# A change to a kernel

A Trainium2 kernel in raw Bass for eight cores. Each change is traced through the code before it is run; then its result is given, and at the end why.

## The inputs

From the reference program:

~~~python
D_MODEL = 1024
BATCH = 8
SEQ = 2048
DEPTH = 2
DEC_BATCH = 128
DEC_SEQ = 8
PAST_LEN = 2048
PAGE_SIZE = 128
N_A = DEPTH // 2
N_B = DEPTH - N_A
MIX_WIDTH = D_MODEL
TOK_WIDTH = MIX_WIDTH // 2
MEM_WIDTH = MIX_WIDTH - TOK_WIDTH
POOL_WINDOWS = (2, 4, 8, 16)
N_POOL_GROUPS = len(POOL_WINDOWS)
POOL_GROUP = TOK_WIDTH // N_POOL_GROUPS
POOL_STATE = max(POOL_WINDOWS) - 1
FOX_HEAD_DIM = 64
FOX_HEADS = TOK_WIDTH // FOX_HEAD_DIM
MEM_HEADS = 4
MEM_HEAD_DIM = MEM_WIDTH // MEM_HEADS
N_MEM = 256
D_FF = -(-8 * D_MODEL // (3 * 256)) * 256
QBLOCK = 128
EPS = 1e-6
FGATE_BIAS = 3.0
def setup_inputs(seed: int = 0) -> dict:
    key = jax.random.key(seed)
    ks = iter(jax.random.split(key, 40))
    nrm = lambda shape, s=1.0: jax.random.normal(next(ks), shape, jnp.float32) * s
    gain = lambda shape: 1.0 + 0.1 * jax.random.normal(next(ks), shape, jnp.float32)
    n_pages = PAST_LEN // PAGE_SIZE
    n_phys = -(-5 * DEC_BATCH * n_pages // 4)
    page_table = jax.random.permutation(next(ks), n_phys)[:DEC_BATCH * n_pages]
    page_table = page_table.reshape(DEC_BATCH, n_pages).astype(jnp.int32)
    return {
        "x_prompt": nrm((BATCH, SEQ, D_MODEL)),
        "x_sample": nrm((DEC_BATCH, DEC_SEQ, D_MODEL)),
        "cache_mem_k": nrm((DEPTH, DEC_BATCH, N_MEM, MEM_HEADS, MEM_HEAD_DIM)),
        "cache_mem_v": nrm((DEPTH, DEC_BATCH, N_MEM, MEM_HEADS, MEM_HEAD_DIM)),
        "state_pool": nrm((N_A, DEC_BATCH, POOL_STATE, TOK_WIDTH)),
        "cache_k": nrm((n_phys, PAGE_SIZE, FOX_HEADS, FOX_HEAD_DIM)),
        "cache_v": nrm((n_phys, PAGE_SIZE, FOX_HEADS, FOX_HEAD_DIM)),
        "cache_logf": jax.nn.log_sigmoid(FGATE_BIAS + nrm((n_phys, PAGE_SIZE, FOX_HEADS))),
        "page_table": page_table,
        "mem_prompt": nrm((BATCH, N_MEM, D_MODEL)),
        "g_mix": gain((DEPTH, D_MODEL)),
        "w_in": nrm((DEPTH, D_MODEL, MIX_WIDTH), D_MODEL ** -0.5),
        "w_out": nrm((DEPTH, MIX_WIDTH, D_MODEL), MIX_WIDTH ** -0.5),
        "g_ffn": gain((DEPTH, D_MODEL)),
        "w_gu": nrm((DEPTH, D_MODEL, 2 * D_FF), D_MODEL ** -0.5),
        "w_down": nrm((DEPTH, D_FF, D_MODEL), D_FF ** -0.5),
        "g_mem": gain((DEPTH, D_MODEL)),
        "w_mem_kv": nrm((DEPTH, D_MODEL, 2 * MEM_WIDTH), D_MODEL ** -0.5),
        "g_mem_q": gain((DEPTH, MEM_HEAD_DIM)),
        "g_mem_k": gain((DEPTH, MEM_HEAD_DIM)),
        "w_pool": nrm((N_A, N_POOL_GROUPS, POOL_GROUP, POOL_GROUP), POOL_GROUP ** -0.5),
        "pool_scale": gain((N_A, TOK_WIDTH)),
        "g_kv": gain((D_MODEL,)),
        "w_kv": nrm((D_MODEL, 2 * TOK_WIDTH), D_MODEL ** -0.5),
        "g_fox_k": gain((FOX_HEAD_DIM,)),
        "w_fg": nrm((D_MODEL, FOX_HEADS), D_MODEL ** -0.5),
        "b_fg": FGATE_BIAS + nrm((FOX_HEADS,), 0.1),
        "g_fox_q": gain((N_B, FOX_HEAD_DIM)),
    }
~~~

## The kernel

This version passes the check below. Parts that the changes do not touch are left out, as marked.

~~~python
import numpy as np
from collections import Counter
import concourse.bass as bass
import concourse.mybir as mybir
from concourse.bass_utils import run_bass_kernel_spmd
F32 = mybir.dt.float32
BF16 = mybir.dt.bfloat16
I32 = mybir.dt.int32
AF = mybir.ActivationFunctionType
ALU = mybir.AluOpType
AX = mybir.AxisListType
D = 1024
# ... lines 13 to 22 left out
NMEM = 256
EPS = 1e-6
TILES = [(0, 512), (512, 512), (1024, 512), (1536, 512), (2048, 128)]
NT = len(TILES)
ORDER = (4, 0, 1, 2, 3)
GROUPS = [(0, 4), (4, 4), (8, 4), (12, 4), (16, 4), (20, 2)]
RSQ128 = 1.0 / float(np.sqrt(128.0))
V_GMIX, V_GFFN, V_GMEM, V_GKV, V_GMQ, V_PSC, V_GFQ, V_GFK, V_BFG, NV, V_GMK, NVALL = 0, 16, 32, 48, 56, 58, 62, 64, 128, 136, 136, 392
# ... lines 31 to 33 left out
class Banks:
    def __init__(self, nc):
        self.t = [nc.alloc_psum_tensor("bank%d" % i, [128, 512], F32) for i in range(8)]
        self.full = [nc.alloc_semaphore("full%d" % i) for i in range(8)]
        self.free = [nc.alloc_semaphore("free%d" % i) for i in range(8)]
        self.nf = [0] * 8
# ... lines 40 to 42 left out
    def take(self, key, ring=(0, 1, 2, 3, 4, 5, 6), fills=1):
        b = ring[self.turn[ring] % len(ring)]
        self.turn[ring] += 1
        u = Use()
        u.t, u.full, u.free, u.nf, u.n = self.t[b], self.full[b], self.free[b], self.nf[b], self.n[b]
        self.nf[b] += fills
        self.n[b] += 1
        assert key not in self.use
        self.use[key] = u
        return u
# ... lines 53 to 57 left out
    def alloc(self, name, shape, dt):
        nbytes = int(np.prod(shape[1:])) * mybir.dt.size(dt)
        assert self.p + nbytes <= self.hi, (name, self.p, nbytes, self.hi)
        t = self.nc.alloc_sbuf_tensor_at(name, list(shape), dt, offset=self.p)
        self.p = (self.p + nbytes + 31) // 32 * 32
        return t
def build_program(nphys=NPHYS):
# ... lines 65 to 102 left out
    ps = Banks(nc)
# ... lines 104 to 113 left out
    hT = [fx.alloc("hT%d" % i, [128, 8, n], F32) for i, (_, n) in enumerate(TILES)]
# ... lines 115 to 118 left out
    ones_b = cb[:, 128:256]
# ... lines 120 to 125 left out
    ar = region(MK1, 4096)
    mkT = [None, ar.alloc("mkT1", [128, 4, NMEM], BF16)]
    mvb = [None, ar.alloc("mvb1", [128, 2, 512], BF16)]
    ar = region(KV0, 33024)
# ... lines 130 to 135 left out
    m_w = region(WIN1, 16384).alloc("m_w", [128, 8, D], BF16)
    p_wout = region(WIN1, 16384).alloc("p_wout", [128, 8, D], BF16)
    ar = region(STG, 45056)
# ... lines 139 to 148 left out
    mkT[0] = ar.alloc("mkT0", [128, 4, NMEM], BF16)
    mvb[0] = ar.alloc("mvb0", [128, 2, 512], BF16)
# ... lines 151 to 154 left out
    ar = Arena(nc, R + STG + 51200, RTOP)
# ... lines 156 to 168 left out
    ar = Arena(nc, early, RTOP)
# ... lines 170 to 175 left out
    ar = region(STG + 45056, 6144)
    sq = [ar.alloc("sq%d" % i, [128, 512], BF16) for i in range(2)]
    rs = [ar.alloc("rs%d" % i, [128, 512], F32) for i in range(2)]
    ar = region(KV0, 33024)
    wgu = [ar.alloc("wgu%d" % i, [128, 8, 2, 256], BF16) for i in range(3)]
    wdn = [None, ar.alloc("wdn1", [128, 4, D], BF16)]
    wdn[0] = region(STG, 8192).alloc("wdn0", [128, 4, D], BF16)
    xn = [None] * NT
    ar = region(STG + 16384, 28672)
    for i in (0, 1, 2, 4):
        xn[i] = ar.alloc("xn%d" % i, [128, 8, TILES[i][1]], BF16)
    ar = Arena(nc, R + STG + 51200, RTOP)
# ... lines 188 to 190 left out
    ar = region(STG + 16384, 24576)
    ystg = [ar.alloc("ystg%d" % i, [128, 1024], F32) for i in range(4)]
    ar = region(KV0, 33024)
    KTp = [ar.alloc("KTp%d" % i, [128, 4, 512], BF16) for i in range(4)]
    Vp = [ar.alloc("Vp%d" % i, [128, 4, 8, 65], BF16) for i in range(4)]
    ar = region(WIN1, 16384)
    f_win = ar.alloc("f_win", [128, 8, D], BF16)
    ar = region(WIN1, 16384)
    f_wout = ar.alloc("f_wout", [128, 8, D], BF16)
    ar = region(STG, 45056)
    wkv = ar.alloc("wkv", [128, 8, D], BF16)
    Xb1 = ar.alloc("Xb1", [128, 8, 512], BF16)
    k_sq = ar.alloc("k_sq", [128, 512], F32)
    k_kb = ar.alloc("k_kb", [128, 512], BF16)
    k_sv = [ar.alloc("k_sv%d" % i, [128, 512], F32) for i in range(2)]
    k_sk = [ar.alloc("k_sk%d" % i, [128, 512], F32) for i in range(2)]
    k_sm = [ar.alloc("k_sm%d" % i, [128, 24], F32) for i in range(2)]
# ... lines 208 to 214 stand in the diff
    qz = [region(MK1, 4096).alloc("qz0", [128, 4, 512], BF16), ar.alloc("qz1", [128, 4, 512], BF16)]
    biasJ = [ar.alloc("biasJ%d" % i, [128, 16, 8], F32) for i in range(2)]
    f_sm = [ar.alloc("f_sm%d" % i, [128, 4], F32) for i in range(2)]
    assert SMP >= STG + 51200
    ar = Arena(nc, R + SMP, RTOP)
    Kg = [ar.alloc("Kg%d" % j, [128, 2, 512], BF16) for j in range(4)]
    Vg = [ar.alloc("Vg%d" % j, [128, 2, 512], BF16) for j in range(4)]
    KTg = ar.alloc("KTg", [128, 4, 2, 128], BF16)
    Qs = ar.alloc("Qs", [128, 8, NSAMP], BF16)
    Q.append(Qs)
# ... lines 225 to 247 left out
    d_ko, d_vo = [sem("d_ko%d" % i) for i in range(2)], [sem("d_vo%d" % i) for i in range(2)]
# ... lines 249 to 258 left out
    s_rsM, s_rsX, s_rsD = sem("s_rsM"), sem("s_rsX"), sem("s_rsD")
    s_rs = sem("s_rs")
# ... lines 261 to 266 left out
    s_xn = sem("s_xn")
# ... lines 268 to 293 left out
    XL = [(xs[:, :], hT[4], 0)] + [(memp[mc * 128:(mc + 1) * 128, :], mT, mc) for mc in range(2)] + [(spool, None, 0)]
    XQ = {4: [0]}
    for i in range(4):
        XQ[i] = list(range(len(XL), len(XL) + 4))
        XL += [(xp[TILES[i][0] + tcn * 128:TILES[i][0] + (tcn + 1) * 128, :], hT[i], tcn) for tcn in range(4)]
# ... lines 299 to 304 left out
    def vcol(c):
        return vecs[:, c:c + 1]
    def bfv(t):
        return t[:, :].bitcast(BF16)
    NORMS = [("mix0", i) for i in ORDER] + [("ffn0", i) for i in range(NT)] + [("kv", 4), ("kv", 0)]
    NORMS += [("kv", i) for i in (1, 2, 3)] + [("mix1", i) for i in range(4)] + [("ffn1", i) for i in range(NT)]
    NIDX = {k: q for q, k in enumerate(NORMS)}
    GCOL = {"mix0": V_GMIX, "mix1": V_GMIX + 8, "ffn0": V_GFFN, "ffn1": V_GFFN + 8, "kv": V_GKV}
    CO = (4, 5, 6, 7, 0, 1, 2, 3)
    FFN_AFTER = {(0, 0): [("pl", 3, 3)], (0, 1): [("pl", 3, 3)], (0, 2): [("op", 0, 4, 7)], (0, 3): [("op", 0, 4, 7)], (0, 4): [("op", 0, 4, 7)],
                 (1, 0): [("op", 1, 2, 7)], (1, 1): [("op", 1, 3, 7)], (1, 2): [("op", 1, 3, 7)], (1, 3): [("op", 1, 4, 7)], (1, 4): [("op", 1, 3, 7)]}
    RSU, RSQ, XB = [], {}, {}
    def rs_use(key, kind, arg):
        RSQ[key] = len(RSU)
        RSU.append((kind, arg))
    XN = len([k for k in NORMS if k[0] == "mix0"]) * 8
    for k in NORMS[NT:]:
        XB[k] = XN
        XN += 16 if k == ("kv", 4) else 8
    for i in ORDER:
        for c in range(4, 8):
            rs_use(("h", 0, i, c), "b", ("ip", 0, i, c))
    for i in range(NT):
        rs_use(("ffn0", i), "x", XB[("ffn0", i)] + 8)
    for k in (("kv", 4), ("kv", 0)):
        rs_use(k, "x", XB[k] + (16 if k[1] == 4 else 8))
    for c in CO:
        rs_use(("h", 1, 4, c), "b", ("ip", 1, 4, c))
    for i in (1, 2, 3):
# ... lines 334 to 345 stand in the diff
    for ti, i in enumerate(ORDER):
        n += 4
        for g in range(4):
            n += 3 if i == 0 else 1
            ZE[("y", i, g)] = n
            ZP[(i, g)] = 6 * ti + (1, 3, 6, 6)[g]
        n += 4 if i >= 3 else 1
        ZE[("edge", i)] = n
# ... lines 354 to 380 left out
    for J in range(4):
        for hh in range(8):
            FQ[(J, hh)] = n
            n += 4 * J + 4
            BLK += [(J, hh, kc) for kc in range(4 * J + 4)]
    NBLK = len(BLK)
    def last_hT(stage, i):
        if stage == "ffn0":
            return ps[("op", 0, i, 7)]
        if stage in ("kv", "mix1"):
# ... lines 391 to 394 left out
    def tensor_program(e):
        cnt = Counter()
        Z0, N0, G0, KT0, SN0 = (0, 1), (3,), (2, 4, 7), (5,), (6,)
        def load_chunk(q):
            e.wait_ge(d_stg[q % 3], 16 * STGN[q])
            for half in range(2):
                u = ps.take(("x", q, half), G0)
# ... lines 402 to 407 left out
        def load_spool():
            e.wait_ge(d_spool, 32)
            for hb in range(2):
                u = ps.take(("sp", hb), G0)
# ... lines 412 to 416 left out
        def norm_sum(key, n, kk, ring=(4,)):
            u = ps.take(("nrm",) + key, ring, fills=0) if kk == 0 else ps[("nrm",) + key]
            if kk == 0 and u.n:
                e.wait_ge(u.free, u.n)
            k = cnt["sq"]
            cnt["sq"] += 1
            NS[key] = k + 1
            e.wait_ge(s_sq, k + 1)
            e.matmul(u.t[:, 0:n], lhsT=ones_b, rhs=sq[k % 2][:, 0:n], start=(kk == 0), stop=(kk == 7)).then_inc(s_nmm, 1)
        def head_sum(stage, i, n, c, ring=(3,)):
            u = ps.take(("nrm", stage, i, c), ring, fills=0)
            if u.n:
                e.wait_ge(u.free, u.n)
            k = cnt["sq"]
            cnt["sq"] += 1
            NS[(stage, i, c)] = k + 1
            e.wait_ge(s_sq, k + 1)
            e.matmul(u.t[:, 0:n], lhsT=bd_b if c < 4 else ones_b, rhs=sq[k % 2][:, 0:n], start=True, stop=True).then_inc(s_nmm, 1)
# ... lines 435 to 454 left out
        def project(key, n, wt, X, ring):
            u = ps.take(key, ring)
            if u.n:
                e.wait_ge(u.free, u.n)
            c = key[-1]
            for kk in range(8):
                mm = e.matmul(u.t[:, 0:n], lhsT=wt[:, kk, c * 128:(c + 1) * 128], rhs=X[:, kk, 0:n], start=(kk == 0), stop=(kk == 7))
            mm.then_inc(u.full, 1)
# ... lines 463 to 469 left out
        def mem_scores(i, h):
            w = ps[("ip", 0, i, 4 + h)]
            e.wait_ge(w.free, w.n + 1)
            for mc in range(2):
# ... lines 474 to 476 left out
                e.matmul(u.t[:, :], lhsT=mkT[0][:, h, mc * 128:(mc + 1) * 128], rhs=p_qm[:, h, :], start=True, stop=True).then_inc(u.full, 1)
# ... lines 478 to 592 left out
        def tile(ti):
            i = ORDER[ti]
            n = TILES[i][1]
            e.wait_ge(s_xn, 8 * (ti + 1))
# ... lines 597 to 630 left out
        def ffn(l):
            blk = 0
            for gi, (j0, nj) in enumerate(GROUPS):
                for jb in range(nj // 2):
# ... lines 635 to 637 left out
                    for i in range(NT):
                        n = TILES[i][1]
                        if blk == 0:
                            e.wait_ge(s_xn, XB[("ffn%d" % l, i)] + 8)
# ... lines 642 to 667 left out
        def slot(k):
            if 0 <= k - 2 < NST:
                values(k - 2)
            if sc_used(k):
                u = ps.take("sc", SCB, fills=0) if SCP[k] == 1 else ps["sc"]
                if SCP[k] == 1:
                    e.wait_ge(u.free, u.n)
                else:
                    e.wait_ge(s_sc, SC[("begin", k)])
                if k - 1 < NST:
                    mm = scores(k - 1, u)
                if k >= 3 and LAST[k - 3]:
                    w = ps[("so", k - 3 - STEPS[k - 3][2])]
                    e.wait_ge(w.free, w.n + 1)
                    mm = e.transpose(bfv(u.t)[:, 512:640], On[NLAST[k - 3] % 2][:, :], ident_b)
                mm.then_inc(s_scp, 1)
            if k < NST:
                e.wait_ge(d_Kg[k % 4], 16 * (k // 4 + 1))
                u = ps.take(("kt", k), KTB)
                if u.n:
                    e.wait_ge(u.free, u.n)
                for c in range(4):
                    for r in range(2):
                        o = (c * 2 + r) * 128
                        mm = e.transpose(bfv(u.t)[:, o:o + 128], Kg[k % 4][:, r, c * 128:(c + 1) * 128], ident_b)
                mm.then_inc(u.full, 1)
# ... lines 694 to 713 left out
        def values(k):
# ... lines 715 to 730 left out
            if LAST[k]:
                if kind == "f":
# ... lines 733 to 736 left out
                    e.matmul(u.t[:, 128:129], lhsT=Pn[:, :, :].rearrange("p c q -> p (c q)"), rhs=ones_b[:, 0:1],
                             start=False, stop=True, skip_group_check=True).then_inc(s_son, 1)
        def kv_chunk(q, X, cs):
            for what in range(3):
                u = ps.take(("kv", q, what), (what,))
                if u.n:
                    e.wait_ge(u.free, u.n)
                for kk in range(8):
                    if what < 2:
                        mm = e.matmul(u.t[:, :], lhsT=X[:, kk, cs], rhs=wkv[:, kk, what * 512:(what + 1) * 512], start=(kk == 0), stop=(kk == 7))
# ... lines 747 to 749 left out
        def kv_transpose(q):
            u = ps.take(("kvt", q), (3,))
# ... lines 752 to 757 left out
        def keys_and_values():
            for kk in range(8):
                norm_sum(("kv", 4), NSAMP, kk)
            for kk in range(8):
                norm_sum(("kv", 0), 512, kk)
            e.wait_ge(d_win[1], 32)
            e.wait_ge(d_cb, 32)
            e.wait_ge(s_xn, XB[("kv", 4)] + 16)
            for m, c in enumerate(CO):
                project(("ip", 1, 4, c), NSAMP, f_win, Xb[1][:, :, 128:256], (0, 1, 2))
                if m:
                    head_sum("mix1", 4, NSAMP, CO[m - 1])
            head_sum("mix1", 4, NSAMP, CO[7])
            e.wait_ge(d_wkv, 32)
            e.wait_ge(d_wfg, 16)
            kv_chunk(0, Xb[1], slice(0, 128))
            kv_transpose(0)
            u = ps.take(("lfc", 4), (2,))
# ... lines 776 to 780 left out
            for i in range(4):
                X = Xb[i % 2]
                nxt = ("kv", i + 1) if i < 3 else ("mix1", 0)
                e.wait_ge(s_xn, XB[("kv", i)] + 8)
                for tcn in range(4):
# ... lines 786 to 789 left out
                    if tcn < 2:
                        for kk in range(4 * tcn, 4 * tcn + 4):
                            norm_sum(nxt, 512, kk)
                    slot(2 * gc)
                    slot(2 * gc + 1)
            kv_transpose(16)
        def log_forgets():
            u = ps.take(("lfc", 0), (3,))
            if u.n:
                e.wait_ge(u.free, u.n)
            e.wait_ge(s_lfd, 2)
            for dd in range(16):
                mm = e.matmul(u.t[:, dd * 8:128], lhsT=cst[:, C_UT:C_UT + 128] if dd == 0 else ones_f,
                              rhs=lf_all[:, 0:16 - dd, :].rearrange("p g h -> p (g h)"), start=(dd == 0), stop=(dd == 15), skip_group_check=True)
            mm.then_inc(u.full, 1)
        def log_forget_ends():
            w = ps[("lfc", 0)]
            u = ps.take(("lfe", 0), (3,))
            if u.n:
# ... lines 809 to 855 stand in the diff
            c = hd // 2
            nq0 = max(0, kc - 4 * J) * 128
            u = ps.take(("fs", x), SR)
            if u.n:
                e.wait_ge(u.free, u.n)
            if kc == 0:
                e.wait_ge(s_qz, 2 + J * 8 + hd + 1)
            e.matmul(u.t[:, nq0:512], lhsT=KTp[kc // 4][:, c, (kc % 4) * 128:(kc % 4 + 1) * 128], rhs=qz[hd % 2][:, c, nq0:512],
                     start=True, stop=True).then_inc(u.full, 1)
        def fox_values(x):
            J, hd, kc = BLK[x]
            nq0 = max(0, kc - 4 * J)
            acc = ps.take(("fa", J, hd), AR, fills=0) if kc == 0 else ps[("fa", J, hd)]
# ... lines 869 to 878 left out
        def fox_transpose(J, half):
            u = ps.take(("ot", J, half), SR)
# ... lines 881 to 889 left out
        def fox_out(J, c):
            if c == 0:
                e.wait_ge(d_wout[1], 32)
                for w in (ps[("ot", J, 0)], ps[("ot", J, 1)], ps[("mN", 1, J, 3)]):
                    e.wait_ge(w.free, w.n + 1)
            project(("op", 1, J, c), 512, f_wout, Q[J], SR)
        def attention():
            fox_scores(0)
            fox_scores(1)
            for x in range(NBLK):
# ... lines 900 to 903 left out
                if x % 4 == 1:
                    slot(64 + x // 4)
# ... lines 906 to 912 left out
            for c in range(8):
                if c < 3:
                    slot(144 + c)
                fox_out(3, c)
                norm_sum(("ffn1", 0), 512, c)
            w = ps["sc"]
            e.wait_ge(w.free, w.n + 1)
            for c in range(8):
                project(("op", 1, 4, c), NSAMP, f_wout, Qs, SR)
                norm_sum(("ffn1", 1), 512, c)
        def write_y():
            q = 0
            for i, (c0, n) in enumerate(TILES):
                w = last_hT("y", i)
                e.wait_ge(w.free, w.n + 1)
                for tcn in range(n // 128):
                    for half in range(2):
                        u = ps.take(("y", q, half))
# ... lines 931 to 943 left out
    def scalar_program(e):
        cnt = Counter()
        def square(src, n):
            k = cnt["sq"]
            cnt["sq"] += 1
            if k >= 2:
                e.wait_ge(s_nmm, k - 1)
            e.activation(out=sq[k % 2][:, 0:n], in_=src, func=AF.Square).then_inc(s_sq, 1)
        def rstd(key, n, dim, buf, done):
            u = ps[("nrm",) + key]
            e.wait_ge(s_nmm, NS[key])
            e.activation(out=buf[:, 0:n], in_=u.t[:, 0:n], func=AF.Ln, scale=1.0 / dim, bias=EPS).then_inc(u.free, 1)
            e.wait_ge(u.free, u.n + 1)
            e.activation(out=buf[:, 0:n], in_=buf[:, 0:n], func=AF.Exp, scale=-0.5).then_inc(done, 1)
        def rs_turn(key):
            r = RSQ[key]
            if r >= 2:
                kind, arg = RSU[r - 2]
                if kind == "x":
                    e.wait_ge(s_xn, arg)
                else:
                    w = ps[arg]
                    e.wait_ge(w.free, w.n + 1)
            return rs[r % 2]
        def norm_rs(stage, i):
            rstd((stage, i), TILES[i][1], float(D), rs_turn((stage, i)), s_rs)
# ... lines 970 to 1001 left out
        def mem_rs(l, mc):
            m = l * 2 + mc
            e.wait_ge(s_mk, 5 * m + 2)
            e.activation(out=m_sm[:, 4:8], in_=m_sm[:, 0:4], func=AF.Ln, scale=1.0 / 128, bias=EPS).then_inc(s_mka, 1)
            e.wait_ge(s_mka, 3 * m + 1)
            e.activation(out=m_sm[:, 8:12], in_=m_sm[:, 4:8], func=AF.Exp, scale=-0.5).then_inc(s_mka, 1)
# ... lines 1008 to 1014 left out
        def mem_probs(i, h):
# ... lines 1016 to 1020 left out
            for mc in range(2):
                u = ps[("ms", 0, i, h, mc)]
                e.wait_ge(u.full, u.nf + 1)
                e.activation(out=p_Pm[h % 2][:, mc, :], in_=u.t[:, :], func=AF.Exp, scale=RSQ128).then_inc(u.free, 1)
        def mem_den(i, h):
# ... lines 1026 to 1032 left out
            e.activation(out=rsD[:, :], in_=u.t[:, :], func=AF.Ln).then_inc(u.free, 1)
            e.wait_ge(u.free, u.n + 1)
            e.activation(out=rsD[:, :], in_=rsD[:, :], func=AF.Exp, scale=-1.0).then_inc(s_rsD, 1)
        def pool_scale(i, g):
# ... lines 1037 to 1045 left out
            e.activation(out=(cat if i < 4 else cat4)[:, g, 0:n], in_=u.t[:, 0:n], func=AF.Identity, scale=vcol(V_PSC + g)).then_inc(u.free, 1)
        def slot0(s):
            b = s - 1
            if 0 <= b < BPC:
# ... lines 1050 to 1052 left out
                e.activation(out=p_Pms[b % 2][:, :], in_=ps[("s0",)].t[:, 0:64], func=AF.Exp, scale=RSQ128).then_inc(s_p0, 1)
            b = s - 2
            if 0 <= b < BPC:
# ... lines 1056 to 1059 left out
                e.activation(out=buf[:, 0:32], in_=ps[("s0",)].t[:, 96:128], func=AF.Ln).then_inc(s_r0, 1)
                e.wait_ge(s_r0, 2 * b + 1)
                e.activation(out=buf[:, 32:64], in_=buf[:, 0:32], func=AF.Exp, scale=-1.0).then_inc(s_r0, 1)
# ... lines 1063 to 1104 left out
        def tile(ti):
# ... lines 1106 to 1110 left out
            for m in range(8):
                if m < 4 and ti >= 2:
                    mem_probs(ORDER[ti - 1], m)
                if m == 4 and ti < 4:
                    e.wait_ge(s_xn, 8 * (ti + 1))
# ... lines 1116 to 1184 left out
        def slot(k):
            k -= 1
            if not 0 <= k < NST:
                return
            kind, b, j = STEPS[k]
            if k >= 2:
                e.wait_ge(s_pvs, k - 1)
            e.wait_ge(s_set, NSET)
            e.wait_ge(s_sc, SC[("t", k)])
            P = Pg[k % 2]
            if kind == "m":
                e.activation(out=P[:, :, :, 0:8].rearrange("p r c q -> p (r c) q"), in_=tmpS[:, :].rearrange("p (x q) -> p x q", q=16)[:, :, 0:8], func=AF.Exp).then_inc(s_pg, 1)
            else:
                e.activation(out=P[:, :, :, 0:16].rearrange("p r c q -> p (r c) q"), in_=tmpS[:, :].rearrange("p (x q) -> p x q", q=16), func=AF.Exp).then_inc(s_pg, 1)
                if j == 3:
                    e.wait_ge(s_sc, SC[("n", b)])
                    if b:
                        e.wait_ge(s_son, b)
                    e.activation(out=Pn[:, :, 0:16], in_=tmpN[:, :].rearrange("p (c q) -> p c q", c=4), func=AF.Exp).then_inc(s_pn, 1)
# ... lines 1204 to 1209 left out
        def kv_values(q):
            u = ps[("kv", q, 1)]
            if q >= 2:
                e.wait_ge(s_kd, 3 * (q - 2) + 2)
                e.wait_ge(d_vo[q % 2], 16 * (q // 2))
            e.wait_ge(u.full, u.nf + 1)
            e.copy(out=k_sv[q % 2][:, :], in_=u.t[:, :]).then_inc(u.free, 1)
        def kv_rs(q):
# ... lines 1218 to 1221 left out
            e.activation(out=sm[:, 8:16], in_=sm[:, 0:8], func=AF.Ln, scale=1.0 / 64, bias=EPS).then_inc(s_ka, 1)
            e.wait_ge(s_ka, 4 * q + 2)
            e.activation(out=sm[:, 16:24], in_=sm[:, 8:16], func=AF.Exp, scale=-0.5).then_inc(s_ka, 1)
# ... lines 1225 to 1230 left out
        def soft_plus(lo, hi):
            e.activation(out=lf_all[:, lo:hi, :], in_=lraw[:, lo:hi, :], func=AF.Exp, scale=-1.0).then_inc(s_lfa, 1)
            cnt["lf"] += 1
            e.wait_ge(s_lfa, cnt["lf"])
            e.activation(out=lraw[:, lo:hi, :], in_=lf_all[:, lo:hi, :], func=AF.Ln, bias=1.0).then_inc(s_lfa, 1)
            cnt["lf"] += 1
        def keys_and_values():
# ... lines 1238 to 1241 left out
            for m, c in enumerate(CO):
                head_square(1, 4, NSAMP, c)
                if m:
                    head_rs(1, 4, NSAMP, CO[m - 1])
            head_rs(1, 4, NSAMP, CO[7])
# ... lines 1247 to 1253 left out
            for i in range(4):
# ... lines 1255 to 1258 left out
                for tcn in range(4):
# ... lines 1260 to 1263 left out
                    if tcn < 2:
                        for kk in range(4 * tcn, 4 * tcn + 4):
                            square(hT[j % 4][:, kk, :], 512)
                    if tcn == 1:
                        norm_rs("kv" if j < 4 else "mix1", j % 4)
                    slot(2 * gc)
                    kv_cast(gc + 1)
                    slot(2 * gc + 1)
            w = ps[("kv", 16, 2)]
            e.wait_ge(w.free, w.n + 1)
            soft_plus(0, 16)
# ... lines 1275 to 1282 stand in the diff
                    if i == 0 and m == 1:
                        u = ps[("lfc", 0)]
                        e.wait_ge(u.full, u.nf + 1)
                        e.copy(out=fcum[:, :, :].rearrange("p g h -> p (g h)"), in_=u.t[:, 0:128]).then_inc(u.free, 1)
                    if i == 0 and m == 3:
# ... lines 1288 to 1321 stand in the diff
                nq0 = max(0, kc - 4 * J) * 128
                if hd == 0 and kc == 0:
                    e.wait_ge(s_bias, J + 1)
                if x == 0:
                    w = ps[("mN", 1, 3, 3)]
                    e.wait_ge(w.full, w.nf + 1)
                u = ps[("fs", x)]
                if x >= 4:
                    e.wait_ge(s_pv, x - 3)
                e.wait_ge(u.full, u.nf + 1)
                e.activation(out=PT[x % 4][:, nq0:512], in_=u.t[:, nq0:512], func=AF.Exp, scale=0.125,
                             bias=biasJ[J % 2][:, kc, hd:hd + 1]).then_inc(u.free, 1)
                if x % 4 == 1:
                    slot(64 + x // 4)
            for w in (ps[("fs", NBLK - 1)], ps[("fa", 3, 7)], last_hT("ffn1", 0)):
                e.wait_ge(w.free, w.n + 1)
            for c in range(8):
                if c < 3:
                    slot(144 + c)
                square(hT[0][:, c, :], 512)
            norm_rs("ffn1", 0)
# ... lines 1343 to 1362 left out
    def vector_program(e):
# ... lines 1364 to 1375 left out
        def mem_norm(l):
# ... lines 1377 to 1379 left out
            for kk in range(8):
                e.scalar_tensor_tensor(out=mn[:, kk, :], in0=mT[:, kk, :], scalar=vcol(V_GMEM + l * 8 + kk), in1=rsM[:, :],
                                       op0=ALU.mult, op1=ALU.mult).then_inc(s_mn, 1)
        def mem_sums(l, mc):
# ... lines 1384 to 1389 left out
            e.tensor_tensor(out=m_sk[:, :], in0=m_ktok[:, :], in1=m_ktok[:, :], op=ALU.mult).then_inc(s_mk, 1)
# ... lines 1391 to 1394 left out
            e.tensor_copy(out=mvb[l][:, mc, :], in_=m_sv[:, :]).then_inc(s_mk, 1)
        def mem_keys(l, mc):
# ... lines 1397 to 1399 left out
            e.tensor_tensor(out=h4(m_sk[:, :]), in0=h4(m_ktok[:, :]), in1=m_sm[:, 8:12].unsqueeze(2).to_broadcast([128, 4, 128]),
                            op=ALU.mult).then_inc(s_mk, 1)
            e.wait_ge(s_mk, 5 * m + 4)
            e.tensor_tensor(out=h4(m_sk[:, :]), in0=h4(m_sk[:, :]), in1=gmk[:, l * 128:(l + 1) * 128].unsqueeze(1).to_broadcast([128, 4, 128]),
                            op=ALU.mult).then_inc(s_mk, 1)
        def mem_turned(l, mc):
            u = ps[("mkt", l, mc)]
            e.wait_ge(u.full, u.nf + 1)
            e.tensor_copy(out=mkT[l][:, :, mc * 128:(mc + 1) * 128], in_=h4(bfv(u.t)[:, 0:512])).then_inc(u.free, 1)
        def norm_chunk(ti, kk):
            i = ORDER[ti]
            n = TILES[i][1]
            if kk == 0:
                e.wait_ge(s_rsX, ti + 1)
# ... lines 1414 to 1416 left out
            e.scalar_tensor_tensor(out=p_X[ti % 2][:, kk, 0:n], in0=hT[i][:, kk, :], scalar=vcol(V_GMIX + kk), in1=rsX[:, 0:n],
                                   op0=ALU.mult, op1=ALU.mult).then_inc(s_xn, 1)
        def query(i, c):
# ... lines 1420 to 1428 left out
            e.wait_ge(s_rs, r + 1)
            e.scalar_tensor_tensor(out=(p_qm[:, c - 4, 0:n] if i < 4 else cat4[:, c, :]), in0=u.t[:, 0:n], scalar=vcol(V_GMQ), in1=rs[r % 2][:, 0:n],
                                   op0=ALU.mult, op1=ALU.mult).then_inc(u.free, 1)
        def mem_mult(i, h):
# ... lines 1433 to 1441 left out
            e.tensor_tensor(out=cat[:, 4 + h, :], in0=u.t[:, :], in1=rsD[:, :], op=ALU.mult).then_inc(u.free, 1)
        def slot0(s):
# ... lines 1444 to 1452 left out
            if 0 <= b < BPC:
                e.wait_ge(s_r0, 2 * b + 2)
                e.tensor_tensor(out=cat4[:, 4:8, b * 8:(b + 1) * 8], in0=ps[("s0",)].t[:, 64:96].rearrange("p (c t) -> p c t", c=4),
                                in1=smem[b % 2][:, 32:64].rearrange("p (c t) -> p c t", c=4), op=ALU.mult).then_inc(s_o0 if b < BPC - 1 else ps[("s0",)].free, 1)
        def add_out0(i, c):
# ... lines 1458 to 1460 left out
            e.tensor_tensor(out=hT[i][:, c, :], in0=u.t[:, 0:n], in1=hT[i][:, c, :], op=ALU.add).then_inc(u.free, 1)
        def ffn_norm(l, i, kk):
            if kk == 0:
                r = RSQ[("ffn%d" % l, i)]
                e.wait_ge(s_rs, r + 1)
# ... lines 1466 to 1471 left out
            e.scalar_tensor_tensor(out=xn[i][:, kk, :], in0=hT[i][:, kk, :], scalar=vcol(V_GFFN + 8 * l + kk), in1=rs[r % 2][:, 0:TILES[i][1]],
                                   op0=ALU.mult, op1=ALU.mult).then_inc(s_xn, 1)
# ... lines 1474 to 1498 left out
        def pooled(ti, g):
# ... lines 1500 to 1502 left out
            scale = 1.0 / (2 << g)
# ... lines 1504 to 1629 left out
        def ffn(l):
            blk = 0
            for gi, (j0, nj) in enumerate(GROUPS):
                for jb in range(nj // 2):
                    for i in range(NT):
# ... lines 1635 to 1638 left out
                        for jj in range(2):
# ... lines 1640 to 1642 left out
                            e.tensor_tensor(out=aT[i][:, 2 * jb + jj, :], in0=u.t[:, 0:n], in1=sg[(blk * 2 * NT + 2 * i + jj) % 2][:, 0:n], op=ALU.mult).then_inc(u.free, 1)
# ... lines 1644 to 1649 left out
                for i in range(NT):
# ... lines 1651 to 1653 left out
                    for c in range(8):
                        u = ps[("dn", l, gi, i, c)]
                        e.wait_ge(u.full, u.nf + 1)
                        e.tensor_tensor(out=hT[i][:, c, :], in0=u.t[:, 0:n], in1=hT[i][:, c, :], op=ALU.add).then_inc(u.free, 1)
# ... lines 1658 to 1666 left out
        def slot(k):
            if k + 1 < NST and STEPS[k + 1][0] == "f" and STEPS[k + 1][2] == 0:
                prefix(STEPS[k + 1][1])
            if sc_used(k):
                sc_read(k)
            if k < NST:
                u = ps[("kt", k)]
                if k:
                    e.wait_ge(s_scp, SCP[k])
                e.wait_ge(u.full, u.nf + 1)
                e.tensor_copy(out=KTg[:, :, :, :].rearrange("p c r s -> p (c r s)"), in_=bfv(u.t)[:, :]).then_inc(u.free, 1)
            if k >= 2 and k - 2 < NST and LAST[k - 2]:
                finish(k - 2)
        def sc_read(k):
            s, o, bank = k - 1, k - 3, ps["sc"].t
            e.wait_ge(s_scp, SCP[k])
            if s < NST:
# ... lines 1684 to 1686 left out
                if kind == "m":
                    e.tensor_scalar(out=tmpS[:, :].rearrange("p (x q) -> p x q", q=16)[:, :, 0:8], in0=bank[:, 0:128].rearrange("p (x q) -> p x q", q=16)[:, :, 0:8],
                                    scalar1=RSQ128, scalar2=None, op0=ALU.mult).then_inc(s_sc, 1)
                else:
                    if j == 0:
                        e.wait_ge(s_sc, SC[("b", b)])
                    e.scalar_tensor_tensor(out=tmpS[:, :].rearrange("p (x t) -> p x t", t=8), in0=bank[:, 0:128].rearrange("p (x t) -> p x t", t=8), scalar=0.125,
                                           in1=biasb[b % 2][:, 2 * j:2 * j + 2, :].rearrange("p r h -> p (r h)").unsqueeze(2).to_broadcast([128, 16, 8]),
                                           op0=ALU.mult, op1=ALU.add).then_inc(s_sc, 1)
                if kind == "f" and j == 3:
# ... lines 1697 to 1700 left out
                    e.scalar_tensor_tensor(out=tmpN[:, :].rearrange("p (x t) -> p x t", t=8), in0=bank[:, 128:192].rearrange("p (x t) -> p x t", t=8), scalar=0.125,
                                           in1=nfnew[:, :].unsqueeze(2).to_broadcast([128, 8, 8]), op0=ALU.mult, op1=ALU.add).then_inc(s_sc, 1)
                if kind == "f" and j == 4:
                    e.wait_ge(s_pn, b + 1)
                    e.tensor_tensor(out=Pn[:, :, 0:16].rearrange("p c (x t) -> p c x t", t=8), in0=Pn[:, :, 0:16].rearrange("p c (x t) -> p c x t", t=8),
                                    in1=masks_b[:, b * 8:(b + 1) * 8].unsqueeze(1).unsqueeze(1).to_broadcast([128, 4, 2, 8]), op=ALU.mult).then_inc(s_pm, 1)
# ... lines 1707 to 1725 left out
        def finish(k):
# ... lines 1727 to 1739 left out
            e.tensor_scalar(out=On[n % 2][:, :], in0=u.t[:, 0:128], scalar1=rden[n % 2][:, 0:1], scalar2=None, op0=ALU.mult).then_inc(u.free, 1)
        def query_head(i, n, c):
            r = RSQ[("h", 1, i, c)]
            u = ps[("ip", 1, i, c)]
            e.wait_ge(s_rs, r + 1)
            e.scalar_tensor_tensor(out=Q[i][:, c, 0:n], in0=u.t[:, 0:n], scalar=vcol(V_GFQ if c < 4 else V_GMQ + 1), in1=rs[r % 2][:, 0:n],
                                   op0=ALU.mult, op1=ALU.mult).then_inc(u.free, 1)
        def normal(key, gains, i, kk, dst):
            n = TILES[i][1]
            r = RSQ[key]
            e.wait_ge(s_rs, r + 1)
            e.scalar_tensor_tensor(out=dst, in0=hT[i][:, kk, :], scalar=vcol(gains + kk), in1=rs[r % 2][:, 0:n], op0=ALU.mult, op1=ALU.mult).then_inc(s_xn, 1)
# ... lines 1752 to 1766 left out
        def kv_keys(q):
            u = ps[("kv", q, 0)]
            if q >= 2:
                e.wait_ge(d_ko[q % 2], 16 * (q // 2))
            e.wait_ge(s_ka, 4 * q + 3)
            e.tensor_tensor(out=h3(k_sk[q % 2][:, :]), in0=h3(u.t[:, :]), in1=k_sm[q % 2][:, 16:24].unsqueeze(2).to_broadcast([128, 8, 64]),
                            op=ALU.mult).then_inc(u.free, 1)
            e.wait_ge(u.free, u.n + 1)
            e.tensor_tensor(out=h3(k_sk[q % 2][:, :]), in0=h3(k_sk[q % 2][:, :]), in1=vecs[:, V_GFK:V_GFK + 64].unsqueeze(1).to_broadcast([128, 8, 64]),
                            op=ALU.mult).then_inc(s_kd, 1)
# ... lines 1777 to 1781 left out
        def keys_and_values():
            w = ps[("dn", 0, 5, 4, 7)]
            e.wait_ge(w.full, w.nf + 1)
            for i in range(NT):
                w = last_hT("kv", i)
                e.wait_ge(w.free, w.n + 1)
            for kk in range(8):
                normal(("kv", 4), V_GKV, 4, kk, Xb[1][:, kk, 0:128])
            for kk in range(8):
                normal(("kv", 4), V_GMIX + 8, 4, kk, Xb[1][:, kk, 128:256])
# ... lines 1792 to 1799 left out
            for kk in range(8):
                normal(("kv", 0), V_GKV, 0, kk, Xb[0][:, kk, :])
            for c in CO:
                query_head(4, NSAMP, c)
            e.wait_ge(s_set, NSET)
            w = ps[("ip", 1, 4, 3)]
            e.wait_ge(w.free, w.n + 1)
            for c in range(4):
                for hh in range(2):
                    hp = slice(hh * 64, hh * 64 + 64)
                    e.tensor_copy(out=qbd[hp, c, :, hh * 8:(hh + 1) * 8], in_=Qs[hp, c, :].rearrange("p (b t) -> p b t", b=BPC)).then_inc(s_set, 1)
# ... lines 1811 to 1816 left out
            e.tensor_scalar(out=lf_all[:, 16, :], in0=lraw[:, 16, :], scalar1=-1.0, scalar2=None, op0=ALU.mult).then_inc(s_lfd, 1)
            u = ps[("lfc", 4)]
            e.wait_ge(u.full, u.nf + 1)
            e.tensor_scalar(out=nfnew[:, :], in0=u.t[:, 0:8], scalar1=-1.0, scalar2=None, op0=ALU.mult).then_inc(u.free, 1)
            for i in range(4):
                j = i + 1
                for tcn in range(4):
# ... lines 1824 to 1830 left out
                    slot(2 * gc)
# ... lines 1832 to 1834 left out
                    if tcn >= 2:
                        for kk in range(4 * tcn - 8, 4 * tcn - 4):
                            if j < 4:
                                normal(("kv", j), V_GKV, j, kk, Xb[j % 2][:, kk, :])
                            else:
                                normal(("mix1", 0), V_GMIX + 8, 0, kk, Xb[0][:, kk, :])
                    slot(2 * gc + 1)
            kv_turned(16)
            e.wait_ge(s_lfa, 4)
            e.tensor_scalar(out=lf_all[:, 0:16, :], in0=lraw[:, 0:16, :], scalar1=-1.0, scalar2=None, op0=ALU.mult).then_inc(s_lfd, 1)
        def queries():
            for i in range(4):
                if i == 2:
                    for p in range(2):
                        e.wait_ge(d_ko[p], 16 * (9 - p))
                        e.wait_ge(d_vo[p], 16 * (9 - p))
# ... lines 1851 to 1868 stand in the diff
            e.wait_ge(s_rs, r + 1)
            e.wait_ge(u.full, u.nf + 1)
            e.tensor_tensor(out=Q[i][:, 4 + hd, :], in0=u.t[:, :], in1=rs[r % 2][:, :], op=ALU.mult).then_inc(u.free, 1)
        def fox_bias(J):
            if J == 0:
                w = ps[("lfe", 0)]
                e.wait_ge(w.free, w.n + 1)
            elif J >= 2:
                w = ps[("fs", FQ[(J - 1, 0)] - 1)]
# ... lines 1878 to 1881 left out
        def fox_mask(x):
# ... lines 1883 to 1886 left out
            e.tensor_tensor(out=PT[x % 4][:, nq0:nq0 + 128], in0=PT[x % 4][:, nq0:nq0 + 128], in1=ut_b, op=ALU.mult).then_inc(s_msk, 1)
        def fox_normal(J, hd):
# ... lines 1889 to 1900 left out
            e.tensor_tensor(out=otok[:, :, hd, :], in0=accv[:, :, 0:64], in1=f_sm[q % 2][:, 0:4].unsqueeze(2).to_broadcast([128, 4, 64]),
                            op=ALU.mult).then_inc(acc.free, 1)
        def fox_turned(J, half):
            u = ps[("ot", J, half)]
            e.wait_ge(u.full, u.nf + 1)
            e.tensor_copy(out=Q[J][:, 0:4, half * 256:half * 256 + 256].rearrange("p c (q t) -> p q c t", q=2),
                          in_=bfv(u.t)[:, :].rearrange("p (q c t) -> p q c t", q=2, c=4)).then_inc(u.free, 1)
        def add_out(i, n, c):
            u = ps[("op", 1, i, c)]
            e.wait_ge(u.full, u.nf + 1)
            e.tensor_tensor(out=hT[i][:, c, :], in0=u.t[:, 0:n], in1=hT[i][:, c, :], op=ALU.add).then_inc(u.free, 1)
        def fox_pad(J, c):
            w = ps[("ip", 1, J, c)]
# ... lines 1914 to 1917 left out
            for hh in range(2):
                hp = slice(hh * 64, hh * 64 + 64)
                e.tensor_copy(out=qz[hh][hp, c, :], in_=Q[J][hp, c, :]).then_inc(s_qz, 1)
        def attention():
            w = ps[("mN", 1, 3, 3)]
            e.wait_ge(w.full, w.nf + 1)
            for hh in range(2):
                e.memset(qz[hh][64 - hh * 64:128 - hh * 64, :, :], 0.0).then_inc(s_qz, 1)
# ... lines 1926 to 1979 left out
    def gpsimd_program(e):
# ... lines 1981 to 1983 left out
        def page_indices():
            e.wait_ge(d_ptb, 16)
            e.wait_ge(d_cint, 16)
            e.tensor_scalar(out=itmp[:, :], in0=ptb[:, :], scalar1=8, scalar2=None, op0=ALU.mult).then_inc(s_idx, 1)
            e.tensor_scalar(out=rg8[:, :], in0=cint[:, :], scalar1=8, scalar2=None, op0=ALU.mult).then_inc(s_idx, 1)
            e.tensor_scalar(out=itmp2[:, :], in0=ptb[:, :], scalar1=64, scalar2=None, op0=ALU.mult).then_inc(s_idx, 1)
# ... lines 1990 to 2065 left out
        def load_ffn(l):
# ... lines 2067 to 2073 left out
            for gi, (j0, nj) in enumerate(GROUPS):
                for jb in range(nj // 2):
# ... lines 2076 to 2081 left out
                    for what in range(2):
                        e.dma_start(out=ws[:, :, what, :], in_=w_gu[l][:, what * DFF + j * 128:what * DFF + j * 128 + 256].rearrange("(k p) n -> p k n", p=128)).then_inc(d_wgu[q % 3], 16)
# ... lines 2084 to 2137 left out
    def sync_program(e):
# ... lines 2139 to 2164 left out
        for mc in range(2):
# ... lines 2166 to 2172 left out
        for mc in range(2):
# ... lines 2174 to 2180 left out
        for q in range(17):
# ... lines 2182 to 2184 left out
            e.dma_start(out=(vrp if q else vrs)[r0:r0 + 128, :], in_=k_sv[q % 2][:, :]).then_inc(d_vo[q % 2], 16)
            e.wait_ge(s_kd, 3 * q + 3)
            e.dma_start(out=(krp if q else krs)[r0:r0 + 128, :], in_=k_sk[q % 2][:, :]).then_inc(d_ko[q % 2], 16)
# ... lines 2188 to 2204 left out
        for i in range(2):
            e.wait_ge(d_ko[i], 16 * (9 - i))
            e.wait_ge(d_vo[i], 16 * (9 - i))
# ... lines 2208 to 2308 left out
~~~

## The check

Each version is built for the chip and then run in the instruction-level simulator with its race detector on. The run must end, and the outputs must be finite and agree with the reference within bounds. A version can fail by a data race, a semaphore race, a deadlock, NaN or inf, wrong values, a read of memory that it has not written, or a refusal by the build. The simulator fills memory that was never written with NaN and refuses most reads of bytes that still belong to an earlier tile.

## Change 1, to the kernel above

~~~diff
--- before.py
+++ after.py
@@ -208,7 +208,8 @@
     Xb = [region(STG + 36864, 8192).alloc("Xb0", [128, 8, 512], BF16), Xb1]
     ar = region(STG, 36864)
     Q = [ar.alloc("Q%d" % i, [128, 8, 512], BF16) for i in range(4)]
-    Pm = [ar.alloc("Pm%d" % i, [128, 2, 512], BF16) for i in range(2)]
+    Pm = ar.alloc("Pm", [128, 2, 512], BF16)
+    rsQ = ar.alloc("rsQ", [128, 512], F32)
     ar = region(STG + 32768, 51200 - 32768)
     PT = [ar.alloc("PT%d" % i, [128, 512], BF16) for i in range(4)]
     otok = ar.alloc("otok", [128, 4, 8, 64], BF16)
@@ -334,12 +335,11 @@
         rs_use(("kv", i), "x", XB[("kv", i)] + 8)
     rs_use(("mix1", 0), "x", XB[("mix1", 0)] + 8)
     for i in range(4):
-        for c in CO:
-            rs_use(("h", 1, i, c), "b", ("ip", 1, i, c))
-        if i < 3:
-            rs_use(("mix1", i + 1), "x", XB[("mix1", i + 1)] + 8)
-        for hh in range(4):
-            rs_use(("d", i, hh), "b", ("mN", 1, i, hh))
+        for m in range(9):
+            if m:
+                rs_use(("h", 1, i, CO[m - 1]), "b", ("ip", 1, i, CO[m - 1]))
+            if 4 <= m < 8:
+                rs_use(("d", i, m - 4), "b", ("mN", 1, i, m - 4))
     for i in range(NT):
         rs_use(("ffn1", i), "x", XB[("ffn1", i)] + 8)
     ZE, ZP, n = {}, {}, 2
@@ -809,47 +809,60 @@
                 e.wait_ge(u.free, u.n)
             e.wait_ge(w.free, w.n + 1)
             e.matmul(u.t[:, 0:32].rearrange("p (j h) -> p j h", j=4), lhsT=cst[:, C_E127:C_E127 + 128], rhs=fcum[:, 3::4, :], start=True, stop=True).then_inc(u.full, 1)
+        RM = (2, 3)
         def queries():
             for i in range(4):
-                e.wait_ge(s_xn, XB[("mix1", i)] + 8)
+                if i == 0:
+                    e.wait_ge(s_xn, XB[("mix1", 0)] + 8)
                 for m, c in enumerate(CO):
-                    project(("ip", 1, i, c), 512, f_win, Xb[0], (0, 1, 2))
+                    if 1 <= m <= 4 and i < 3:
+                        for kk in (2 * m - 2, 2 * m - 1):
+                            norm_sum(("mix1", i + 1), 512, kk)
+                    if m == 0:
+                        slot(32 + 8 * i)
+                    query_project(i, m, c)
                     if m:
-                        head_sum("mix1", i, 512, CO[m - 1])
-                    if i < 3:
-                        norm_sum(("mix1", i + 1), 512, m)
+                        head_sum("mix1", i, 512, CO[m - 1], RM)
                     if i == 0 and m == 1:
                         log_forgets()
                     if i == 0 and m == 3:
                         log_forget_ends()
-                    slot(32 + 8 * i + m)
-                head_sum("mix1", i, 512, CO[7])
-                memory(i)
-        def memory(i):
-            RM = (0, 1, 2, 3)
-            def keys(hd):
-                w = ps[("ip", 1, i, 4 + hd)]
+                    if m >= 4:
+                        mem_scores1(i, m - 4)
+                    if m:
+                        slot(32 + 8 * i + m)
+                    if m >= 4:
+                        mem_values1(i, m - 4)
+                head_sum("mix1", i, 512, CO[7], RM)
+        def query_project(i, m, c):
+            u = ps.take(("ip", 1, i, c), (0, 1))
+            if u.n:
+                e.wait_ge(u.free, u.n)
+            for kk in range(8):
+                if m == 0 and i:
+                    e.wait_ge(s_xn, XB[("mix1", i)] + kk + 1)
+                mm = e.matmul(u.t[:, :], lhsT=f_win[:, kk, c * 128:(c + 1) * 128], rhs=Xb[0][:, kk, :], start=(kk == 0), stop=(kk == 7))
+            mm.then_inc(u.full, 1)
+        def mem_scores1(i, hd):
+            w = ps[("ip", 1, i, 4 + hd)]
+            e.wait_ge(w.free, w.n + 1)
+            for mc in range(2):
+                u = ps.take(("ms", 1, i, hd, mc), RM)
+                if u.n:
+                    e.wait_ge(u.free, u.n)
+                e.matmul(u.t[:, :], lhsT=mkT[1][:, hd, mc * 128:(mc + 1) * 128], rhs=Q[i][:, 4 + hd, :], start=True, stop=True).then_inc(u.full, 1)
+        def mem_values1(i, hd):
+            for mc in range(2):
+                w = ps[("ms", 1, i, hd, mc)]
                 e.wait_ge(w.free, w.n + 1)
+            for what in range(2):
+                u = ps.take(("mD" if what == 0 else "mN", 1, i, hd), RM)
+                if u.n:
+                    e.wait_ge(u.free, u.n)
                 for mc in range(2):
-                    u = ps.take(("ms", 1, i, hd, mc), RM)
-                    if u.n:
-                        e.wait_ge(u.free, u.n)
-                    e.matmul(u.t[:, :], lhsT=mkT[1][:, hd, mc * 128:(mc + 1) * 128], rhs=Q[i][:, 4 + hd, :], start=True, stop=True).then_inc(u.full, 1)
-            keys(0)
-            for hd in range(4):
-                if hd < 3:
-                    keys(hd + 1)
-                for mc in range(2):
-                    w = ps[("ms", 1, i, hd, mc)]
-                    e.wait_ge(w.free, w.n + 1)
-                for what in range(2):
-                    u = ps.take(("mD" if what == 0 else "mN", 1, i, hd), RM)
-                    if u.n:
-                        e.wait_ge(u.free, u.n)
-                    for mc in range(2):
-                        mm = e.matmul(u.t[:, :], lhsT=ones_b if what == 0 else mvb[1][:, mc, hd * 128:(hd + 1) * 128],
-                                      rhs=Pm[hd % 2][:, mc, :], start=(mc == 0), stop=(mc == 1))
-                    mm.then_inc(u.full, 1)
+                    mm = e.matmul(u.t[:, :], lhsT=ones_b if what == 0 else mvb[1][:, mc, hd * 128:(hd + 1) * 128],
+                                  rhs=Pm[:, mc, :], start=(mc == 0), stop=(mc == 1))
+                mm.then_inc(u.full, 1)
         SR, AR = (0, 1, 2), (3, 4)
         def fox_scores(x):
             J, hd, kc = BLK[x]
@@ -1275,8 +1288,9 @@
         def queries():
             for i in range(4):
                 for m, c in enumerate(CO):
-                    if i < 3:
-                        square(hT[i + 1][:, m, :], 512)
+                    if m < 4 and i < 3:
+                        for kk in (2 * m, 2 * m + 1):
+                            square(hT[i + 1][:, kk, :], 512)
                     head_square(1, i, 512, c)
                     if m:
                         head_rs(1, i, 512, CO[m - 1])
@@ -1288,34 +1302,35 @@
                         u = ps[("lfe", 0)]
                         e.wait_ge(u.full, u.nf + 1)
                         e.copy(out=fend[:, :, :].rearrange("p g h -> p (g h)"), in_=u.t[:, 0:32]).then_inc(u.free, 1)
+                    if i == 0 and m == 4:
+                        for p in range(2):
+                            e.wait_ge(d_ko[p], 16 * (9 - p))
+                            e.wait_ge(d_vo[p], 16 * (9 - p))
+                    if m >= 4:
+                        mem_probs1(i, m - 4)
                     slot(32 + 8 * i + m)
+                    if m >= 4:
+                        mem_den1(i, m - 4)
+                    if m == 4 and i < 3:
+                        if i:
+                            e.wait_ge(s_xn, XB[("mix1", i)] + 8)
+                        rstd(("mix1", i + 1), 512, float(D), rsQ, s_rsX)
                 head_rs(1, i, 512, CO[7])
-                if i < 3:
-                    norm_rs("mix1", i + 1)
-                memory(i)
-        def memory(i):
-            def probs(hd):
-                if i or hd >= 2:
-                    w = ps[("mN", 1, i if hd >= 2 else i - 1, (hd - 2) % 4)]
-                    e.wait_ge(w.full, w.nf + 1)
-                for mc in range(2):
-                    u = ps[("ms", 1, i, hd, mc)]
-                    e.wait_ge(u.full, u.nf + 1)
-                    e.activation(out=Pm[hd % 2][:, mc, :], in_=u.t[:, :], func=AF.Exp, scale=RSQ128).then_inc(u.free, 1)
-            if i == 0:
-                for p in range(2):
-                    e.wait_ge(d_ko[p], 16 * (9 - p))
-                    e.wait_ge(d_vo[p], 16 * (9 - p))
-            probs(0)
-            for hd in range(4):
-                if hd < 3:
-                    probs(hd + 1)
-                r = rs_turn(("d", i, hd))
-                u = ps[("mD", 1, i, hd)]
+        def mem_probs1(i, hd):
+            if i or hd:
+                w = ps[("mN", 1, i if hd else i - 1, (hd - 1) % 4)]
+                e.wait_ge(w.full, w.nf + 1)
+            for mc in range(2):
+                u = ps[("ms", 1, i, hd, mc)]
                 e.wait_ge(u.full, u.nf + 1)
-                e.activation(out=r[:, :], in_=u.t[:, :], func=AF.Ln).then_inc(u.free, 1)
-                e.wait_ge(u.free, u.n + 1)
-                e.activation(out=r[:, :], in_=r[:, :], func=AF.Exp, scale=-1.0).then_inc(s_rs, 1)
+                e.activation(out=Pm[:, mc, :], in_=u.t[:, :], func=AF.Exp, scale=RSQ128).then_inc(u.free, 1)
+        def mem_den1(i, hd):
+            r = rs_turn(("d", i, hd))
+            u = ps[("mD", 1, i, hd)]
+            e.wait_ge(u.full, u.nf + 1)
+            e.activation(out=r[:, :], in_=u.t[:, :], func=AF.Ln).then_inc(u.free, 1)
+            e.wait_ge(u.free, u.n + 1)
+            e.activation(out=r[:, :], in_=r[:, :], func=AF.Exp, scale=-1.0).then_inc(s_rs, 1)
         def attention():
             for x in range(NBLK):
                 J, hd, kc = BLK[x]
@@ -1851,18 +1866,18 @@
                 for m, c in enumerate(CO):
                     if m:
                         query_head(i, 512, CO[m - 1])
+                    if m >= 5:
+                        memory(i, m - 5)
                     slot(32 + 8 * i + m)
-                query_head(i, 512, CO[7])
                 w = ps[("ip", 1, i, 3)]
                 e.wait_ge(w.full, w.nf + 1)
-                for part in range(2):
-                    if i < 3:
-                        for kk in range(4 * part, 4 * part + 4):
-                            normal(("mix1", i + 1), V_GMIX + 8, i + 1, kk, Xb[0][:, kk, :])
-                    if part == 0:
-                        memory(i, 0)
-                for hd in range(1, 4):
-                    memory(i, hd)
+                if i < 3:
+                    e.wait_ge(s_rsX, NT + i + 1)
+                    for kk in range(8):
+                        e.scalar_tensor_tensor(out=Xb[0][:, kk, :], in0=hT[i + 1][:, kk, :], scalar=vcol(V_GMIX + 8 + kk), in1=rsQ[:, :],
+                                               op0=ALU.mult, op1=ALU.mult).then_inc(s_xn, 1)
+                query_head(i, 512, CO[7])
+                memory(i, 3)
         def memory(i, hd):
             r = RSQ[("d", i, hd)]
             u = ps[("mN", 1, i, hd)]
~~~

### Trace

1. Hunks in order.
   - Buffers: two `Pm` buffers become one, and the freed 2048 bytes become `rsQ` (F32).
   - `RSU` is reordered: no `mix1` uses for i+1, and head and `d` uses interleave.
   - TensorE `queries`: projections move to banks (0,1). Head sums, `ms`, `mD` and `mN` go to `RM = (2, 3)`, norm sums run two per m at m=1..4, and the memory steps interleave at m>=4.
   - ScalarE: squares two per m at m<4, `mem_probs1`/`mem_den1` around the slot, and the norm's rstd into `rsQ` with `s_rsX`.
   - VectorE: `memory` at m>=5, then `Xb[0]` from `rsQ`, then the last head and `memory(i, 3)`.

2. Space. Q0..Q3 take 4·8192=32768 bytes, `Pm` 2048 (to 34816), `rsQ` 512·4=2048 (to 36864). The region is 36864 bytes, an exact fit. The start of `Xb0`, at STG+36864, is untouched.

3. Overlays. `Pm` lies over `k_sk0` and `k_sk1`; `rsQ` lies over the end of `k_sk1` and over `k_sm`. Could the output DMAs or `kv_keys` still read them? ScalarE at i=0, m=4 waits `d_ko[p]` and `d_vo[p]` to `16 * (9 - p)` before `mem_probs1`, and `rsQ` is written later in the same m. The key DMA waits `s_kd` 3q+3, which follows the `k_sm` read through the `u.free` wait. Closed.

4. `PT` lies over `Pm` (PT0, PT1) and `rsQ` (PT2, PT3). ScalarE at x==0 waits `mN(1,3,3)` full. TensorE reached that only after `s_xn` for `mix1` 3, which the last `rsQ` readers raise. Both overlays are ordered.

5. Square order. ScalarE for i<3: n0 n1 h0, n2 n3 h1, n4 n5 h2, n6 n7 h3, h4..h7. TensorE: m=1 gives n0 n1 and head sum h0; m=2 n2 n3 h1; m=3 n4 n5 h2; m=4 n6 n7 h3; then h4..h7. The counters agree, so `sq[k % 2]` and `NS` match.

6. `RSU` order: h0 h1 h2 h3 d0 h4 d1 h5 d2 h6 d3 h7. ScalarE calls `head_rs(CO[m-1])` and then `mem_den1(m-4)` in each m, and h7 last: the same. Waits on r-2: d1 waits `mN(i,0)` free, from VectorE `memory(i,0)` at m=5; h7 waits query head CO[6] at m=7; the next h0 waits `mN(i,3)` free at the end of i. Each consumer needs only earlier ScalarE work. Removing `mix1` i+1 leaves no printed reader of its `RSQ`, since VectorE now waits `s_rsX`.

7. `s_rsX` values. `norm_chunk` waits ti+1, so the mix0 norms account for 5. The new wait is NT+i+1: 6, 7, 8 for i=0..2, matched by one rstd each. Rewriting `rsQ` at i=1 and i=2 waits `XB[("mix1", i)] + 8`, so the previous eight reads are over. No printed line raises `s_rsX` otherwise.

8. `Xb[0]` overwrite. VectorE waits `ip(1,i,3)` full, the last projection (CO[7]=3), so every read is done. TensorE at i+1 waits `+ kk + 1` per chunk, and VectorE raises `s_xn` in kk order. Closed both ways.

9. Ring `RM` has 24 takes per i, so its phase repeats; no other printed take names (2,3). From bank 2: h0→2, h1→3, h2→2; m=4: h3→3, ms 2,3, mD 2, mN 3; m=5: h4→2, ms 3,2, mD 3, mN 2; m=6 like m=4; m=7 like m=5; h7→3. At m=5 the first ms needs `mN0` freed by `memory(i,0)`. VectorE runs that after query head CO[4], which needs h4, issued before the scores. The second ms needs h4 freed by its Ln. At m=6 h5 needs `mD1`, freed at the end of ScalarE's m=5. Next i: h0→2 needs `mN3`, freed by `memory(i,3)` at the end of VectorE's trip. No cycle.

10. Do `log_forgets` and `log_forget_ends`, both on bank 3, block? At m=1, h0 is on 2, so `lfc` does not need `head_rs(CO[0])`. That matters: ScalarE reaches that rstd only after `head_square` of c1, which needs n2's matmul at TensorE's m=2. At m=2, n2 and n3 come before the projection; then ScalarE frees h0 and copies `lfc`, and h1 takes bank 3. At m=3, `lfe` needs h1 freed, which follows the c2 square, which needs n4, issued at the head of m=3. It proceeds. The other phase of the ring would stall at m=1, but a first take of a fresh ring starts at index 0; the initialisation of `turn` is left out.

11. Projections on two banks: m=2 needs c0 freed, through `head_rs(CO[0])` at ScalarE's m=1, behind n2. The norm sums precede the projection in the same m, so n2 is issued. m=3 needs n4, m=4 needs n6, m=5 needs n7; each is issued first. For i=3, with no norms, c2's square needs only h0's matmul. No stall.

12. Slots. TensorE keeps consecutive k: slot(32+8i) first, the rest after the head sum. `values(k-2)` needs ScalarE's slot k-1, already past. VectorE's slot at m>=5 follows `memory(i, m-5)`, whose `mN` and `d` were made in the previous m. At i+1, TensorE's slot(40) needs VectorE work from slot(39), issued before the tail. The waits inside `values` and `SC` are partly left out.

13. Single `Pm`. `mem_probs1` waits the previous `mN` full (hd=0 uses i-1, hd 3), after both `mD` and `mN` reads. `mem_values1` waits both `ms` banks freed, so both exponentials landed. Ordered.

14. Start of attention. `biasJ` and `f_sm` begin at STG+45056, over `sq`. The last head sum now comes after `mN(1,3,3)`, so that full count no longer covers it. VectorE itself ran `query_head(3, 512, CO[7])` first, which waits `s_rs`, which follows that matmul. `qz0` over `mkT1`/`mvb1` is covered by `mN(1,3,3)`, the last read of `mvb1`, issued after the last read of `mkT1`. `qz1` and `otok` over `Xb0` follow the last projection.

15. Operands: the new `scalar_tensor_tensor` takes F32 SBUF inputs and bf16 output, as `normal` did. PSUM hand-offs between engines for the takes from `RM` all go through `full`, `free` or `s_nmm`; the Trainium skill's PSUM page reports a collision for two engines in one bank × quadrant, and no such pair is left unordered here.

16. Weighing. No race or wrong count was found. The riskiest piece is the ring order around bank 3 at i=0, m=1..3, closed by the norm sums placed before `query_project`. The riskiest access is `rsQ`, closed by the `s_xn` wait before its rstd. The forecast is that the version passes, with a deadlock in the two-bank ring as the remaining doubt.

Verdict before the run: it passes the check (chance of passing: 83 in 100).

### Result

The version passed the check. It also gave the right result on a Trainium2 chip.

## Why change 1 passed

A near version deadlocked:

~~~text
DeadlockException: Deadlock detected!
simulate(): machine quiescent with 5 timeline(s) still parked — deadlock:
  Core 0: PE waits for ACT, ACT waits for PE.
  Core 0: PE is stuck at I-7604 (EventSemaphore, just before kernel.py:853): free3 (Sem111) is 124 and must be >= 125. ACT I-19847 (Activation, kernel.py:1326) would add 1, but comes 1 instruction after I-19846, where ACT is stuck; 130 more instructions would add to it.
  Core 0: ACT is stuck at I-19846 (EventSemaphore, just before kernel.py:1326): full3 (Sem103) is 87 and must be >= 88. PE I-7605 (Matmult, kernel.py:853) would add 1, but comes 1 instruction after I-7604, where PE is stuck; 99 more instructions would add to it.
[cut]
~~~

From that version to this one:

~~~diff
--- before.py
+++ after.py
@@ -1867,7 +1867,7 @@
                     if m:
                         query_head(i, 512, CO[m - 1])
-                    slot(32 + 8 * i + m)
                     if m >= 5:
                         memory(i, m - 5)
+                    slot(32 + 8 * i + m)
                 w = ps[("ip", 1, i, 3)]
                 e.wait_ge(w.full, w.nf + 1)
~~~

In the change, bank 3 is the tight place. From `RM = (2, 3)`, `mN` of head 0 is on bank 3 at m=4. The first `ms` of head 1 takes bank 3 at m=5, so PE waits in `mem_scores1` for `memory(i, 0)` on VectorE to free it. PE issues `slot(32 + 8 * i + m)` only after `mem_scores1`. VectorE's slot waits for work of PE's slot of the same k: `e.wait_ge(u.full, u.nf + 1)` on `("kt", k)`. VectorE must therefore free the bank before its own slot, and the lines `if m >= 5:` / `memory(i, m - 5)` stand before `slot(32 + 8 * i + m)`.

The near version has those two swapped. VectorE then waits for PE's slot, PE for bank 3, and `memory` stands behind the VectorE slot. The message shows PE before the `ms` matmul with free3 at 124 and 125 needed, and ACT before the `Exp` into `Pm` with full3 at 87 and 88 needed. ACT is held up by PE's missing scores: the message gives PE's next matmul as the add that full3 lacks. It also names that `Exp` as an add to free3, but the `Exp` frees the very use that PE has not yet filled, so the missing 125th count must come from an earlier use of bank 3. The printed part of the message has no line for VectorE, so its link is read from the code; the trip is likely i=0, m=5, the first where the cycle closes. The deciding rule, that each engine issues its own instructions in order, comes from the code's order together with the message.

The trace in hindsight. Steps 9 and 12 decided it. Step 9 put the first `ms` of m=5 on bank 3 behind `mN0`. Step 12 noted that VectorE's slot "follows `memory(i, m-5)`". The two together exclude the near version's cycle, though the trace did not say that the swapped order would deadlock. Step 16 named bank 3 at i=0, m=1..3 as the riskiest piece; the near run broke in the score matmuls, likely at m=5.



The 24 takes per i, the bank phases and the byte sums recount. Step 10 rested on the left-out start of `turn`, step 12 on left-out waits in `values` and `SC`, and step 7 on left-out mix0 raises of `s_rsX`. The pass settles the doubt about a deadlock in the two-bank ring for this build.

To carry over. When memory steps are interleaved with slots on a two-bank ring, check for each take which engine frees the bank, and that this freeing stands before any wait of that engine on work the taking engine issues after the take.
